# A change to a kernel

A Trainium2 kernel in Tile. Each change is traced through the code before it is run; then its result is given, and at the end why.

## The inputs

From the reference program:

~~~python
D_MODEL = 1024
BATCH = 1
SEQ = 1024
DEPTH = 1
MIX_WIDTH = D_MODEL
MLSTM_WIDTH = D_MODEL // 2
MLSTM_HEADS = 4
MLSTM_HEAD_DIM = MLSTM_WIDTH // MLSTM_HEADS
CHUNK = 64
CONV_WIDTH = 4
POOL_WIDTH = MIX_WIDTH - MLSTM_WIDTH
POOL_WINDOWS = (2, 4, 8, 16)
POOL_GROUP = POOL_WIDTH // len(POOL_WINDOWS)
N_IN = 4 * MLSTM_WIDTH + 2 * MLSTM_HEADS + POOL_WIDTH
MEM_LEN = 256
XATTN_HEADS = 4
XATTN_HEAD_DIM = D_MODEL // XATTN_HEADS
N_EXPERTS = 16
N_GROUPS = 4
EXPERTS_PER_GROUP = N_EXPERTS // N_GROUPS
TOP_K = 2
D_EXPERT = D_MODEL // 4
MOE_BLOCK = 128
DEEPNORM_ALPHA = (2 * DEPTH) ** 0.25
DEEPNORM_BETA = (8 * DEPTH) ** -0.25
LN_EPS = 1e-5
kernel_name = "hybrid_mlstm_pool_memxattn_groupmoe_deepnorm"
_drawn_inputs = setup_inputs
def setup_inputs(seed: int = 0) -> dict:
    key = jax.random.key(seed)
    ks = jax.random.split(key, 24)
    f32 = jnp.float32
    D, L_ = D_MODEL, DEPTH
    beta = DEEPNORM_BETA
    nrm = lambda k, shape, s: jax.random.normal(k, shape, f32) * s
    col_scale = jnp.asarray(np.concatenate([
        np.ones(2 * MLSTM_WIDTH), np.full(MLSTM_WIDTH, beta), np.ones(MLSTM_WIDTH + 2 * MLSTM_HEADS),
        np.full(POOL_WIDTH, beta)]).astype(np.float32))
    kv_scale = jnp.asarray(np.concatenate([np.ones(D), np.full(D, beta)]).astype(np.float32))
    return {
        "x": nrm(ks[0], (BATCH, SEQ, D), 1.0),
        "mem": nrm(ks[1], (BATCH, MEM_LEN, D), 1.0),
        "w_in": nrm(ks[2], (L_, D, N_IN), D ** -0.5) * col_scale,
        "b_i": nrm(ks[3], (L_, MLSTM_HEADS), 0.1),
        "b_f": jnp.linspace(3.0, 6.0, MLSTM_HEADS, dtype=f32)[None, :] + nrm(ks[4], (L_, MLSTM_HEADS), 0.1),
        "conv_qk": nrm(ks[5], (L_, CONV_WIDTH, 2 * MLSTM_WIDTH), CONV_WIDTH ** -0.5),
        "head_norm_g": 1.0 + nrm(ks[6], (L_, MLSTM_WIDTH), 0.05),
        "pool_w": nrm(ks[7], (L_, len(POOL_WINDOWS), POOL_GROUP, POOL_GROUP), POOL_GROUP ** -0.5),
        "pool_scale": 1.0 + nrm(ks[8], (L_, POOL_WIDTH), 0.1),
        "w_mix_out": nrm(ks[9], (L_, MIX_WIDTH, D), MIX_WIDTH ** -0.5 * beta),
        "ln_mix_g": 1.0 + nrm(ks[10], (L_, D), 0.05),
        "ln_mix_b": nrm(ks[11], (L_, D), 0.02),
        "w_xq": nrm(ks[12], (L_, D, D), D ** -0.5),
        "w_xkv": nrm(ks[13], (L_, D, 2 * D), D ** -0.5) * kv_scale,
        "w_xo": nrm(ks[14], (L_, D, D), D ** -0.5 * beta),
        "ln_x_g": 1.0 + nrm(ks[15], (L_, D), 0.05),
        "ln_x_b": nrm(ks[16], (L_, D), 0.02),
        "router_w": nrm(ks[17], (D, N_EXPERTS), D ** -0.5),
        "router_bias": nrm(ks[18], (N_EXPERTS,), 0.01),
        "w_gate": nrm(ks[19], (L_, N_EXPERTS, D, D_EXPERT), D ** -0.5 * beta),
        "w_up": nrm(ks[20], (L_, N_EXPERTS, D, D_EXPERT), D ** -0.5 * beta),
        "w_down": nrm(ks[21], (L_, N_EXPERTS, D_EXPERT, D), D_EXPERT ** -0.5 * beta),
        "ln_moe_g": 1.0 + nrm(ks[22], (L_, D), 0.05),
        "ln_moe_b": nrm(ks[23], (L_, D), 0.02),
    }
def setup_inputs(seed=0):
    import zlib
    import numpy as np
    out = dict(_drawn_inputs(seed))
    spreads = {}
    factors = {'b_i': 174.604,
     'head_norm_g': 4.965,
     'pool_scale': 2.95,
     'router_bias': 3.05,
     'ln_moe_b': 2.913}
    for name, (base, spread) in spreads.items():
        noise = np.random.default_rng([zlib.crc32(name.encode()), seed]).standard_normal(out[name].shape)
        drawn = base * np.exp(spread * noise) if base else spread * noise
        out[name] = __import__('jax').numpy.asarray(drawn.astype(out[name].dtype))
    for name, factor in factors.items():
        out[name] = (out[name] * factor).astype(out[name].dtype)
    return out
~~~

## The kernel

This version passes the check below. Parts that the changes do not touch are left out, as marked.

~~~python
import math
from contextlib import ExitStack
import concourse.bass as bass
import concourse.tile as tile
from concourse import mybir
from concourse.masks import make_identity
from concourse._compat import with_exitstack
F32 = mybir.dt.float32
F32R = mybir.dt.float32r
I32 = mybir.dt.int32
U32 = mybir.dt.uint32
AF = mybir.ActivationFunctionType
ALU = mybir.AluOpType
AX = mybir.AxisListType
P = 128
D = 1024
T = 1024
NT = T // P
NK = D // P
H = 4
M = 256
NE = 16
FE = 256
L = 128
NC = T // L
ALPHA = 2.0 ** 0.25
EPS = 1e-5
# ... lines 28 to 37 left out
def trunk_kernel(ctx: ExitStack, tc: tile.TileContext, a, out, dbg=None):
    nc = tc.nc
    vec, act, pool, pe, sp = nc.vector, nc.scalar, nc.gpsimd, nc.tensor, nc.sync
    const = ctx.enter_context(tc.tile_pool(name="const", bufs=1))
    slabs = ctx.enter_context(tc.tile_pool(name="slabs", bufs=NSLAB))
    work = ctx.enter_context(tc.tile_pool(name="work", bufs=NW4))
    lnp = ctx.enter_context(tc.tile_pool(name="lnp", bufs=1))
    tiny = ctx.enter_context(tc.tile_pool(name="tiny", bufs=2))
    tiny1 = ctx.enter_context(tc.tile_pool(name="tiny1", bufs=1))
    ps_mm = ctx.enter_context(tc.tile_pool(name="ps_mm", bufs=3, space=bass.MemoryType.PSUM))
    ps_sm = ctx.enter_context(tc.tile_pool(name="ps_sm", bufs=2, space=bass.MemoryType.PSUM))
    dram = ctx.enter_context(tc.tile_pool(name="dram", bufs=1, space=bass.MemoryType.DRAM))
    def slab_r(name):
        return slabs.tile([P, SLAB], F32R, tag="S", name=name)
    def slab_f(name):
        return slabs.tile([P, SLAB], F32, tag="S", name=name)
    def w4(name, dtype=F32):
        return work.tile([P, W4], dtype, tag="w4", name=name)
    def mm(name):
        return ps_mm.tile([P, 1024], F32, tag="mm", name=name)
    def sm(name):
        return ps_sm.tile([P, 512], F32, tag="sm", name=name)
    def split(hi, lo, src, sub=vec):
        act.activation(hi, src, AF.Copy)
        sub.tensor_tensor(lo, src, hi.bitcast(F32), op=ALU.subtract)
    def mm3(ps, lhi, llo, rhi, rlo, first, last):
# ... lines 64 to 70 stand in the diff
            b = zB_order[len(zB_w)]
            raw = w4(f"wbr{b}")
            sp.dma_start(raw[:, :1024], a["wB"][b])
# ... lines 74 to 86 stand in the diff
        xr = w4(f"xr{j}")
        sp.dma_start(xr[:, :T], a["xT"][j])
        wr = w4(f"war{j}")
        sp.dma_start(wr[:, :1032], a["wA"][j])
        s = slab_r(f"xs{j}")
        split(s[:, :1024], s[:, 1024:2048], xr[:, :T])
        xs.append(s)
        s = slab_r(f"was{j}")
        split(s[:, :1032], s[:, 1032:2064], wr[:, :1032])
        was.append(s)
    def xhi(j, lo, n):
        return xs[j][:, lo:lo + n]
    def xlo(j, lo, n):
        return xs[j][:, 1024 + lo:1024 + lo + n]
    ident = const.tile([P, P], F32, name="ident")
    make_identity(nc, ident)
    mhalf = const.tile([P, 4], F32, name="mhalf")
    pool.memset(mhalf, -0.5)
# ... lines 105 to 108 left out
    ii = w4("ii", I32)[:, :P]
# ... lines 110 to 118 left out
    tok1 = const.tile([P, NT], F32, name="tok1")
    vec.tensor_scalar(tok1, ii[:, :NT], 1.0, None, op0=ALU.add)
# ... lines 121 to 126 left out
    vec.tensor_tensor(pe16, pe16, ip, op=ALU.add)
    esel = const.tile([P, NE], F32, name="esel")
    vec.tensor_scalar(esel, iota16, pe16, None, op0=ALU.is_equal)
    rc16 = const.tile([P, 16], F32, name="rc16")
    vec.tensor_scalar(rc16, iota16, 1.0, None, op0=ALU.add)
# ... lines 132 to 134 left out
    gd = dram.tile([2, 32, L], F32, name="gd")
# ... lines 136 to 142 left out
    psc = const.tile([P, 4], F32, name="psc")
# ... lines 144 to 152 left out
    def va(c):
        return vs[c // 4][:, (c % 4) * 516:(c % 4 + 1) * 516].rearrange("p (h e) -> p h e", h=H)
# ... lines 155 to 159 left out
    def zA_mms(ps, t, j):
        for q in range(3):
            o = q * 344
            dst = ps[0][:, q * 512:q * 512 + 344] if q < 2 else ps[1][:, :344]
# ... lines 164 to 200 left out
    act.activation(afg, afg, AF.Exp, scale=-1.0)
    act.activation(lsp, afg, AF.Ln, bias=1.0)
    vec.scalar_tensor_tensor(lsp, fgt, 0.0, lsp, op0=ALU.min, op1=ALU.subtract)
    z32, bb, aa, cm = c32("z32"), c32("bb"), c32("aa"), c32("cm")
    vec.memset(z32, 0.0)
    vec.tensor_tensor_scan(bb, lsp, z32, 0.0, op0=ALU.add, op1=ALU.add)
    vec.tensor_tensor(aa, igt, bb, op=ALU.subtract)
    vec.tensor_tensor_scan(cm, aa, aa, -BIG, op0=ALU.max, op1=ALU.max)
    mrow_ps = sm("mrow_ps")
    pe.transpose(mrow_ps[:1, :32], cm[:, 127:128], ident[:32, :32])
    pe.transpose(mrow_ps[:1, 32:64], bb[:, 127:128], ident[:32, :32])
    mab = const.tile([1, 2, NC, H], F32, name="mab")
    vec.tensor_copy(mab[:, :, :, :].rearrange("p a c h -> p (a c h)"), mrow_ps[:1, :64])
    mch = const.tile([1, NC + 1, H], F32, name="mch")
    vec.memset(mch[:, 0, :], 0.0)
    for h in range(H):
        vec.tensor_tensor_scan(mch[:, 1:, h], mab[:, 0, :, h], mab[:, 1, :, h], 0.0, op0=ALU.max, op1=ALU.add)
    mpT = sm("mpT")
    pe.transpose(mpT[:32, :1], mch[:, :NC, :].rearrange("p c h -> p (c h)"), ident[:1, :1])
    mprev, gmx, ngl = c32("mprev", 1), c32("gmx"), c32("ngl", 1)
    vec.tensor_copy(mprev, mpT[:32, :1])
    vec.tensor_scalar(gmx, cm, mprev, None, op0=ALU.max)
    vec.tensor_scalar(ngl, gmx[:, 127:128], -1.0, None, op0=ALU.mult)
    emt, intr, wst, sot = c32("emt"), c32("intr"), c32("wst"), c32("sot", 1)
    vec.tensor_tensor(emt, bb, gmx, op=ALU.add)
    act.activation(intr, gmx, AF.Exp, bias=mprev, scale=-1.0)
    act.activation(emt, emt, AF.Exp, scale=-1.0)
    act.activation(wst, aa, AF.Exp, bias=ngl)
    act.activation(sot, mprev, AF.Exp, bias=ngl)
    sp.dma_start(gd[0], gmx)
    sp.dma_start(gd[1], intr)
    sp.dma_start(sod[0, :], sot)
    sob = const.tile([P, NC, H], F32, name="sob")
    sp.dma_start(sob[:, :, :].rearrange("p c h -> p (c h)"), sod[0, :].partition_broadcast(P))
    cT = sm("cT")
    for n, src in enumerate((aa, wst, emt)):
        pe.transpose(cT[:, n * 32:(n + 1) * 32], src, ident[:32, :32])
    acol = const.tile([P, NC, H], F32, name="acol")
    wcol = const.tile([P, NC, H], F32, name="wcol")
    ecol = const.tile([P, NC, H], F32, name="ecol")
    for n, dst in enumerate((acol, wcol)):
        vec.tensor_copy(dst[:, :, :].rearrange("p c h -> p (c h)"), cT[:, n * 32:(n + 1) * 32])
    vec.tensor_scalar(ecol[:, :, :].rearrange("p c h -> p (c h)"), cT[:, 64:96], math.sqrt(L), None, op0=ALU.mult)
    qs = [slab_f(f"qs{i}") for i in range(2)]
    ks = [slab_f(f"ks{i}") for i in range(2)]
    def qv(c):
# ... lines 247 to 254 stand in the diff
        pool.memset(zt[:, :3], 0.0)
        act.activation(zt[:, 3:1027], ps, AF.Copy)
        vec.tensor_scalar(cv[:, :1024], zt[:, 3:1027], cw[:, b, 3:4], None, op0=ALU.mult)
        for j in (2, 1, 0):
            vec.scalar_tensor_tensor(cv[:, :1024], zt[:, j:j + 1024], cw[:, b, j:j + 1], cv[:, :1024], op0=ALU.mult, op1=ALU.add)
        act.activation(zt[:, :1024], cv[:, :1024], AF.Sigmoid)
        dst = qs if b < 4 else ks
# ... lines 262 to 267 stand in the diff
        s = slab_r(name)
        split(s[:, :1024], s[:, 1024:2048], raw[:, :1024])
        return s
    def token_product(ps, xT_, w, j0=0, j1=NK):
        for j in range(j0, j1):
            for o in (0, 512):
                mm3(ps[:, o:o + 512], xT_[:, j * P:(j + 1) * P], xT_[:, 1024 + j * P:1024 + (j + 1) * P],
                    w[j][:, o:o + 512], w[j][:, 1024 + o:1024 + o + 512], j == 0, j == NK - 1)
    def transposed(src, name):
        ps = mm(f"tp_{name}")
        for j in range(NK):
            pe.transpose(ps[:, j * P:(j + 1) * P], src[:, j * P:(j + 1) * P], ident)
        return ps
    def transposed_parts(src, name):
        ps = transposed(src, name)
        s = slab_r(f"T_{name}")
        split(s[:, :1024], s[:, 1024:2048], ps[:, :])
        return s
    def paired(name):
        held = []
        def row(t):
            while len(held) <= t // 2:
                held.append(slab_f(f"{name}{len(held)}"))
            return held[t // 2][:, (t % 2) * 1024:(t % 2) * 1024 + 1024]
        return row
    def ln_load(g, b):
        gt, bt = lnp.tile([P, D], F32, tag="lg", name=g), lnp.tile([P, D], F32, tag="lb", name=b)
        sp.dma_start(gt, a[g].partition_broadcast(P))
        sp.dma_start(bt, a[b].partition_broadcast(P))
        return gt, bt
    def layer_norm(x, gb, name, mode):
        mv = tiny.tile([P, 2], F32, tag="mv", name=f"mv_{name}")
        sc = tiny.tile([P, 1], F32, tag="sc", name=f"sc_{name}")
        nb = tiny.tile([P, 1], F32, tag="nb", name=f"nb_{name}")
        if mode == "act":
            sq = slab_f(f"sq_{name}")[:, :D]
            act.activation(sq, x, AF.Copy, accum_out=mv[:, :1])
            vec.tensor_scalar(mv[:, :1], mv[:, :1], 1.0 / D, None, op0=ALU.mult)
            vec.tensor_scalar(nb, mv[:, :1], -1.0, None, op0=ALU.mult)
            act.activation(sq, x, AF.Square, bias=nb, accum_out=mv[:, 1:2])
            vec.tensor_scalar(sc, mv[:, 1:2], 1.0 / D, EPS, op0=ALU.mult, op1=ALU.add)
        else:
            st = tiny.tile([P, 2, 6], F32, tag="st", name=f"st_{name}")
            for k in range(2):
                vec.bn_stats(st[:, k, :], x[:, k * 512:k * 512 + 512])
            vec.bn_aggr(mv, st)
            vec.tensor_scalar(sc, mv[:, 1:2], EPS, None, op0=ALU.add)
        pool.tensor_tensor(sc, sc, mhalf[:, :1], op=ALU.pow)
        if mode == "vec":
            vec.scalar_tensor_tensor(x, x, mv[:, :1], gb[0], op0=ALU.subtract, op1=ALU.mult)
            vec.scalar_tensor_tensor(x, x, sc, gb[1], op0=ALU.mult, op1=ALU.add)
        else:
            vec.scalar_tensor_tensor(nb, mv[:, :1], -1.0, sc, op0=ALU.mult, op1=ALU.mult)
# ... lines 321 to 473 stand in the diff
        return kvs[b // 4][:, o:o + n]
    As = [slab_r(f"As{j}") for j in range(NK)]
    wqs = []
    def wq_prep():
        if len(wqs) < 8:
            wqs.append(weight(a["wxqT"][len(wqs)], f"wq{len(wqs)}"))
    def kv_unit(b):
        s = wks[b]
        ps = sm(f"kvps{b}")
        for j in range(NK):
            o = (j % 4) * 256
            mm3(ps[:, :M], s[:, j * P:(j + 1) * P], s[:, 1024 + j * P:1024 + (j + 1) * P],
                ms[j // 4][:, o:o + M], ms[j // 4][:, 1024 + o:1024 + o + M], j == 0, j == NK - 1)
        split(kvp(b, 0, 0, M), kvp(b, 1, 0, M), ps[:, :M])
    for b in range(16):
        if len(wks) < 16:
            kv_prep()
        else:
            wq_prep()
        kv_unit(b)
    for h in range(H):
        wq_prep()
        wq_prep()
        for j in range(NK):
            if j % 4 == 0:
                pq = mm(f"aps{h}_{j}")
            ps = pq[:, (j % 4) * M:(j % 4 + 1) * M]
            for dc in range(2):
                b = 2 * h + dc
                mm3(ps, wqs[b][:, j * P:(j + 1) * P], wqs[b][:, 1024 + j * P:1024 + (j + 1) * P],
                    kvp(b, 0, 0, M), kvp(b, 1, 0, M), dc == 0, dc == 1)
            split(As[j][:, h * M:(h + 1) * M], As[j][:, 1024 + h * M:1024 + (h + 1) * M], ps)
    pr_ = paired("pss")
    wos = []
    def wo_prep():
        if len(wos) < 8:
            wos.append(weight(a["wxo"][len(wos)], f"wo{len(wos)}"))
    nxt = transposed_parts(x1(0), "x1_0")
    for t in range(NT):
        cur = nxt
        if t + 1 < NT:
            nxt = transposed_parts(x1(t + 1), f"x1_{t + 1}")
        else:
            wo_prep()
            wo_prep()
        ps = mm(f"sc{t}")
        token_product(ps, cur, As)
        nm = tiny.tile([P, 2, H], F32, tag="nm", name=f"nm{t}")
        vec.reduce_max(nm[:, 0, :], ps[:, :].rearrange("p (h m) -> p h m", h=H), axis=AX.X)
        vec.tensor_scalar(nm[:, 0, :], nm[:, 0, :], -1.0 / 16.0, None, op0=ALU.mult)
        pr = pr_(t)
        for h in range(H):
            act.activation(pr[:, h * M:(h + 1) * M], ps[:, h * M:(h + 1) * M], AF.Exp, bias=nm[:, 0, h:h + 1], scale=1.0 / 16.0,
                           accum_out=nm[:, 1, h:h + 1])
        vec.reciprocal(nm[:, 1, :], nm[:, 1, :])
        pr4 = pr.rearrange("p (h m) -> p h m", h=H)
        pool.tensor_tensor(pr4, pr4, nm[:, 1, :, None].to_broadcast([P, H, M]), op=ALU.mult)
    vws = []
    for h in range(H):
        for mc in range(2):
            wo_prep()
            ps = mm(f"vwp{h}_{mc}")
            for dc in range(2):
                b = 8 + 2 * h + dc
                for half in range(2):
                    o = half * 512
                    mm3(ps[:, o:o + 512], kvp(b, 0, mc * P, P), kvp(b, 1, mc * P, P),
                        wos[2 * h + dc][:, o:o + 512], wos[2 * h + dc][:, 1024 + o:1024 + o + 512], dc == 0, dc == 1)
            s = slab_r(f"vws{h}_{mc}")
            split(s[:, :1024], s[:, 1024:2048], ps[:, :])
            vws.append(s)
# ... lines 545 to 550 left out
        return (tiny if tag in ("rs", "ref", "rohs") else tiny1).tile([P, n], dtype, tag=tag, name=name)
    rawbuf, fetched = [], [0]
    experts = {}
    def expert(key, ev):
        src = a["wgu"][bass.ds(ev, 1), :, :].rearrange("o p f -> p (o f)")
        srd = a["wdn"][bass.ds(ev, 1), :, :].rearrange("o p f -> p (o f)")
        wts, bufs = [], {}
# ... lines 558 to 564 left out
        def piece(q, sub=vec):
            raw = bufs[q // 2][:, (q % 2) * 1024:(q % 2 + 1) * 1024]
# ... lines 567 to 651 left out
        vec.scalar_tensor_tensor(cd, kk, float(NE), ef, op0=ALU.mult, op1=ALU.add)
# ... lines 653 to 691 left out
    def split_some(n, upto):
        while n > 0 and splits and order.index(splits[0][0]) <= upto:
            _, piece, done = splits.pop(0)
# ... lines 695 to 706 left out
        vec.tensor_scalar(off, src, 0.0, float(NONE), op0=ALU.is_equal, op1=ALU.mult)
        vec.scalar_tensor_tensor(dst, src, -1.0, off, op0=ALU.add, op1=ALU.add)
    first = {}
# ... lines 710 to 722 left out
        first.update(fc=fc, fe=fe, fei=fei, fcol=fcol)
# ... lines 724 to 733 left out
        first.update(bonus=bonus, bsel=bsel)
# ... lines 735 to 750 left out
        first.update(idx=ixe, gate=gce)
# ... lines 752 to 763 left out
        ps = b_turn(xb, name)
# ... lines 765 to 773 left out
        ps = sm(f"gup{name}")
# ... lines 775 to 782 left out
    def b_fold(hp, name):
        hT = tiny.tile([P, H * 129], F32R, tag="C", name=f"hbT{name}")
# ... lines 785 to 808 left out
    def o_order():
        cps = routes[7]["more"][:, :NE]
        key, keyc, pos, kjnk = tt("key", NE), tt("keyc", 1), tt("pos", 1), tt("kjnk", NE)
        vec.scalar_tensor_tensor(key, cps, 16.0, first["bonus"], op0=ALU.mult, op1=ALU.add)
        vec.scalar_tensor_tensor(kjnk, key, 1.0, esel, op0=ALU.mult, op1=ALU.mult, accum_out=keyc)
        vec.tensor_scalar(kjnk, key, keyc, 0.0, op0=ALU.is_gt, op1=ALU.add, accum_out=pos)
        perm = const.tile([P, NE], F32, name="perm")
        vec.tensor_scalar(perm, iota16, pos, None, op0=ALU.is_equal)
        pbd = w4("pbd")[:, :P]
        vec.tensor_tensor(pbd.rearrange("p (k i) -> p k i", k=8), kmask[:, :, None].to_broadcast([P, 8, NE]),
                          perm[:, None, :].to_broadcast([P, 8, NE]), op=ALU.mult)
        cntp = const.tile([P, 1], F32, name="cntp")
        vec.scalar_tensor_tensor(kjnk, cps, 1.0, esel, op0=ALU.mult, op1=ALU.mult, accum_out=cntp)
        fin.update(perm=perm, pbd=pbd, cntp=cntp, lsum=w4("lsum"))
    def o_sum():
        vec.tensor_tensor(fin["lsum"][:, :2 * P], lists_acc, routes[7]["la"], op=ALU.add)
    def o_lists():
        fin["ips"] = sm("ips")
# ... lines 827 to 835 left out
        fin["gsl"] = const.tile([P, P], F32, name="gsl")
        vec.tensor_copy(fin["gsl"], fin["ips"][:, P:2 * P])
    def o_load():
        for i in order[NEARLY:]:
            add_expert(i, nc.values_load(fin["erow"][:, i:i + 1], engines=SPE, min_val=0, max_val=NE - 1))
    def col(i, k):
        if i < 2 and k == 0:
            return first["idx"][:, i:i + 1], first["gate"][:, i:i + 1]
        r = k * NE + i
        return fin["idx"][:, r:r + 1], fin["gsl"][:, r:r + 1]
# ... lines 846 to 854 stand in the diff
    def p_hi(t):
        S["T", t] = s = slab_r(f"T_p{t}")
        act.activation(s[:, :1024], S["tp", t], AF.Copy)
    def p_lo(t):
        s = S["T", t]
        vec.tensor_tensor(s[:, 1024:2048], S["tp", t], s[:, :1024].bitcast(F32), op=ALU.subtract)
    def xa(t, j):
        if j == 0:
            S["xa", t] = mm(f"xa{t}")
        token_product(S["xa", t], S["T", t], vws, j, j + 1)
    def n_sum(t):
        vec.scalar_tensor_tensor(x2(t), x1(t), ALPHA, S["xa", t], op0=ALU.mult, op1=ALU.add)
    def n_stats(t):
        S["ln", t] = mv, sc, nb = [tiny.tile([P, n], F32, tag=g, name=f"{g}_n2_{t}") for g, n in (("mv", 2), ("sc", 1), ("nb", 1))]
        st = tiny.tile([P, 2, 6], F32, tag="st", name=f"st_n2_{t}")
        for k in range(2):
            vec.bn_stats(st[:, k, :], x2(t)[:, k * 512:k * 512 + 512])
        vec.bn_aggr(mv, st)
        vec.tensor_scalar(sc, mv[:, 1:2], EPS, None, op0=ALU.add)
    def n_scale(t):
        sc = S["ln", t][1]
        pool.tensor_tensor(sc, sc, mhalf[:, :1], op=ALU.pow)
    def n_shift(t):
        mv, sc, nb = S["ln", t]
        vec.scalar_tensor_tensor(nb, mv[:, :1], -1.0, sc, op0=ALU.mult, op1=ALU.mult)
    def n_norm(t):
        mv, sc, nb = S["ln", t]
        act.activation(x2(t), x2(t), AF.Identity, bias=nb, scale=sc)
# ... lines 883 to 885 left out
        vec.tensor_tensor(x2(t), x2(t), gb2[1], op=ALU.add)
    def n_vec(t):
        mv, sc, nb = S["ln", t]
        vec.scalar_tensor_tensor(x2(t), x2(t), mv[:, :1], gb2[0], op0=ALU.subtract, op1=ALU.mult)
        vec.scalar_tensor_tensor(x2(t), x2(t), sc, gb2[1], op0=ALU.mult, op1=ALU.add)
# ... lines 891 to 898 left out
    for t in range(NT):
        B = B0 * t
        end = B + B0
# ... lines 902 to 909 left out
        if t < 6:
# ... lines 911 to 914 left out
            x, lg, group, pick, gate, rank, place, late = (end + o for o in (10.6, 16.3, 18.1, 18.3, 21.3, 24.1, 24.6, 29.3))
        elif t == 6:
            at(end + 0.4, n_vec, t)
            x, lg, group, pick, gate, rank, place, late = (end + o for o in (6.0, 11.0, 12.8, 20.6, 20.7, 22.0, 22.2, 25.5))
        else:
            at(end + 0.4, n_vec, t)
            x, lg, group, pick, gate, rank, place, late = (end + o for o in (5.3, 7.8, 10.8, 11.0, 12.95, 12.9, 13.3, 16.0))
# ... lines 922 to 961 left out
    def e_split(k, eng):
        _, piece, done = first["pieces"][k]
# ... lines 964 to 980 left out
    def eb_hidden(n, j):
        if j == 0:
            S["gup", n] = mm(f"gup{n}")
        b_hidden(S["gup", n][:, :512], experts[f"{blocks[n][0]}"], S["xbT", n], j, j + 1)
    def eb_gate(n):
        S["hb", n] = hb = w4(f"hb{n}")
        act.activation(hb[:, :FE], S["gup", n][:, :FE], AF.Silu if n else AF.Sigmoid)
    def eb_act(n):
        hb, ps = S["hb", n], S["gup", n]
# ... lines 990 to 992 left out
    def eb_flip(n):
        b_flip(S["gup", n][:, 512:], S["hb", n])
    def eb_fold(n):
        S["hT", n] = b_fold(S["gup", n][:, 512:], f"{n}")
    def eb_out(n):
        S["yp", n] = mm(f"yp{n}")
        b_out(S["yp", n], experts[f"{blocks[n][0]}"], S["hT", n])
    def eb_store(n):
        b_store(S["yp", n], *col(*blocks[n]), f"{n}")
# ... lines 1002 to 1004 left out
    for j in range(NK):
        at(E + 0.15 + 0.65 * j, eb_hidden, 0, j)
        at(E + 6.5 + 0.85 * j, eb_hidden, 1, j)
    at(E + 5.8, eb_gate, 0)
    at(E + 10.6, eb_act, 0)
    at(E + 11.4, eb_flip, 0)
    at(E + 11.5, eb_fold, 0)
    at(E + 13.2, eb_out, 0)
    at(E + 15.9, eb_store, 0)
    at(E + 13.0, eb_gate, 1)
    at(E + 13.4, eb_act, 1)
    at(E + 16.1, eb_flip, 1)
# ... lines 1017 to 1025 stand in the diff
        perm, cntp, idx, gsl = fin["perm"], fin["cntp"], fin["idx"], fin["gsl"]
        pps = sm("pps")
        pe.matmul(pps[:NE, NE:NE + 1], perm[:NE, :], ip[:NE, :], start=True, stop=True)
        pe.matmul(pps[:NE, NE + 1:NE + 2], perm[:NE, :], cntp[:NE, :], start=True, stop=True)
        pcol = c16("pcol", 2)
        vec.tensor_copy(pcol, pps[:NE, NE:NE + 2])
        need, thr = c16("need", 8), c16("thr", 8)
        vec.tensor_scalar(thr, iota[:NE, :8], float(P), None, op0=ALU.mult)
        pool.memset(thr[:, :1], BIG)
        pool.affine_select(out=thr[:, 1:2], in_=thr[:, 1:2], pattern=[[0, 1]], compare_op=ALU.is_ge, fill=BIG, base=-NDOUBLE, channel_multiplier=1)
# ... lines 1036 to 1038 left out
        vec.reduce_sum(nrow, need, axis=AX.X)
        vec.tensor_tensor_scan(nscan, need, z8, 0.0, op0=ALU.add, op1=ALU.add)
        xps = sm("xps")
# ... lines 1042 to 1047 left out
        vec.tensor_tensor(ohx, nscan[:, :, None].to_broadcast([NE, 8, NE]), it1[:, None, :].to_broadcast([NE, 8, NE]), op=ALU.is_equal)
# ... lines 1049 to 1052 left out
        lps = sm("lps")
# ... lines 1054 to 1063 left out
    for n in range(2, len(blocks)):
        i, k = blocks[n]
        last = not any(b[0] == i for b in blocks[n + 1:])
        wts = experts[f"{i}"]
        cur = parts
# ... lines 1069 to 1073 left out
        ahead = n if n < 4 else order.index(i) + 1
# ... lines 1075 to 1077 left out
        hT = block_turn(hb, f"{n}")
# ... lines 1079 to 1102 left out
    def z_op(op, t):
        y = ys[t]
        mv, sc, nb = z_tile(t)
        if op == "s":
            st = tiny.tile([P, 2, 6], F32, tag="st", name=f"st_n3_{t}")
# ... lines 1108 to 1144 left out
def kernel(**inputs):
# ... lines 1146 to 1181 left out
    aps = {n: nc.dram_tensor(f"in_{n}", v.shape, mybir.dt.from_np(v.dtype), kind="ExternalInput").ap() for n, v in arrays.items()}
# ... lines 1183 to 1187 left out
~~~

## The check

Each version is built for the chip and then run in the instruction-level simulator with its race detector on. The run must end, and the outputs must be finite and agree with the reference within bounds. A version can fail by a data race, a semaphore race, a deadlock, NaN or inf, wrong values, a read of memory that it has not written, or a refusal by the build. The simulator fills memory that was never written with NaN and refuses most reads of bytes that still belong to an earlier tile. Tile gives a tile its slot at its first write; tiles of one tag take their slots in the order in which the code first writes them, while other ready work may be reordered; a deadlock over slots is found when the kernel is built.

## Change 1, to the kernel above

~~~diff
--- before.py
+++ after.py
@@ -64,7 +64,7 @@
         pe.matmul(ps, lhi, rhi, start=first, stop=False)
         pe.matmul(ps, lhi, rlo, start=False, stop=False)
         pe.matmul(ps, llo, rhi, start=False, stop=last)
-    zB_order = [0, 4, 1, 5, 2, 6, 3, 7, 11, 10, 9, 8]
+    zB_order = [11, 0, 4, 1, 5, 10, 2, 6, 3, 7, 9, 8]
     zB_w = []
     def zB_prep():
         if len(zB_w) < len(zB_order):
@@ -74,13 +74,15 @@
             s = slab_r(f"wb{b}")
             split(s[:, :1024], s[:, 1024:2048], raw[:, :1024])
             zB_w.append(s)
+    def zB_part(ps, n, half, j):
+        s = zB_w[n]
+        mm3(ps[:, half * 512:half * 512 + 512], s[:, j * P:(j + 1) * P], s[:, 1024 + j * P:1024 + (j + 1) * P],
+            xhi(j, half * 512, 512), xlo(j, half * 512, 512), j == 0, j == NK - 1)
     def zB(n):
-        s = zB_w[n]
         ps = mm(f"zB{n}")
         for half in range(2):
             for j in range(NK):
-                mm3(ps[:, half * 512:half * 512 + 512], s[:, j * P:(j + 1) * P], s[:, 1024 + j * P:1024 + (j + 1) * P],
-                    xhi(j, half * 512, 512), xlo(j, half * 512, 512), j == 0, j == NK - 1)
+                zB_part(ps, n, half, j)
         return ps
     xs, was = [], []
     for j in range(NK):
@@ -247,8 +249,7 @@
         return qs[c // 4][:, :2048].rearrange("p (h t) -> p h t", h=H)[:, :, (c % 4) * P:(c % 4 + 1) * P]
     def kv(c):
         return ks[c // 4][:, :2048].rearrange("p (h t) -> p h t", h=H)[:, :, (c % 4) * P:(c % 4 + 1) * P]
-    for n in range(8):
-        zB_prep()
+    def qk_block(n):
         ps = zB(n)
         b = zB_order[n]
         zt, cv = w4(f"zt{b}"), w4(f"cv{b}")
@@ -262,6 +263,48 @@
         for half in range(2):
             pool.tensor_tensor(dst[half][:, (b % 4) * 512:(b % 4 + 1) * 512], zt[:, half * 512:half * 512 + 512],
                                cv[:, half * 512:half * 512 + 512], op=ALU.mult)
+    pwt = lnp.tile([P, D], F32, tag="lg", name="pwt")[:, :512].rearrange("p (g d) -> p g d", g=4)
+    sp.dma_start(pwt, a["pw"])
+    pms = [slab_f(f"pms{i}") for i in range(2)]
+    U = {}
+    def u_copy(g, ps):
+        U[g] = u, wa, wb = w4(f"u{g}"), w4(f"wa{g}"), w4(f"wb{g}")
+        for x in (u, wa, wb):
+            pool.memset(x[:, :16], 0.0)
+        act.activation(u[:, 16:1040], ps, AF.Copy)
+    def u_sums(g):
+        u, wa, wb = U[g]
+        cur, wn = u, (wa, wb)
+        for k in range(g + 1):
+            pool.tensor_tensor(wn[0][:, 16:1040], cur[:, 16:1040], cur[:, 16 - (1 << k):1040 - (1 << k)], op=ALU.add)
+            cur, wn = wn[0], wn[::-1]
+        U[g] = u, cur, wn[0]
+    def u_mean(g):
+        u, cur, pl = U[g]
+        w = 2 << g
+        vec.scalar_tensor_tensor(pl[:, :1024], cur[:, 16:1040], 1.0 / w, u[:, 16:1040], op0=ALU.mult, op1=ALU.subtract)
+        vec.tensor_tensor(cur[:, 16:16 + w], cur[:, 16:16 + w], rc16[:, :w], op=ALU.mult)
+        vec.tensor_tensor(pl[:, :w], cur[:, 16:16 + w], u[:, 16:16 + w], op=ALU.subtract)
+        U[g] = pl
+    def u_product(g, half):
+        pp = sm(f"pp{g}_{half}")
+        pe.matmul(pp, pwt[:, g, :], U[g][:, half * 512:half * 512 + 512], start=True, stop=True)
+        act.activation(pms[half][:, g * 512:g * 512 + 512], pp, AF.Copy, scale=psc[:, g:g + 1])
+    for n in range(10):
+        zB_prep()
+        if zB_order[n] < 8:
+            qk_block(n)
+        else:
+            g = zB_order[n] - 8
+            u_copy(g, zB(n))
+            u_sums(g)
+            u_mean(g)
+        for m, g in ((2, 3), (7, 2)):
+            if n == m:
+                for half in range(2):
+                    u_product(g, half)
+    zB_prep()
+    zB_prep()
     def weight(src, name):
         raw = w4(f"{name}r")
         sp.dma_start(raw[:, :1024], src)
@@ -321,153 +364,241 @@
             act.activation(x, x, AF.Identity, bias=nb, scale=sc)
             pool.tensor_tensor(x, x, gb[0], op=ALU.mult)
             pool.tensor_tensor(x, x, gb[1], op=ALU.add)
-    chunks = {}
     def v4(x):
         return x.rearrange("p (h t) -> p h t", h=H)
     def n_of(x, h):
         o = (h // 2) * 512 + (h % 2) * 129
         return x[:, o:o + 129]
-    def mlstm_1(c):
-        t1, t2 = w4(f"t1_{c}"), w4(f"t2_{c}")
-        chunks[c] = t1, t2
-        gb, kw, qi = t1[:, :512], t1[:, 512:1024], t2[:, :512]
-        sp.dma_start(gb, gd[0, 4 * c:4 * c + 4, :].rearrange("h t -> (h t)").partition_broadcast(P))
+    K = {}
+    def c_load(c):
+        K["t", c] = t1 = w4(f"t1_{c}")
+        sp.dma_start(t1[:, :512], gd[0, 4 * c:4 * c + 4, :].rearrange("h t -> (h t)").partition_broadcast(P))
+        if c in (1, 2):
+            if c == 1:
+                K["early"] = lnp.tile([P, D], F32, tag="lb", name="qi_early")
+            K["qi", c] = K["early"][:, (c - 1) * 512:c * 512]
+        elif c > 2:
+            K["qi", c] = w4(f"qi{c}")[:, :512]
+        if c > 0:
+            sp.dma_start(K["qi", c], gd[1, 4 * c:4 * c + 4, :].rearrange("h t -> (h t)").partition_broadcast(P))
+    def c_mask(c):
+        gb = K["t", c][:, :512]
         pool.affine_select(out=v4(gb), in_=v4(gb), pattern=[[0, H], [1, L]], compare_op=ALU.is_ge, fill=BIG, base=0, channel_multiplier=-1)
+    def c_inter(c):
         if c > 0:
-            sp.dma_start(qi, gd[1, 4 * c:4 * c + 4, :].rearrange("h t -> (h t)").partition_broadcast(P))
-            pool.tensor_tensor(v4(qi), v4(qi), qv(c), op=ALU.mult)
+            pool.tensor_tensor(v4(K["qi", c]), v4(K["qi", c]), qv(c), op=ALU.mult)
+    def c_exp(c):
+        gb = K["t", c][:, :512]
         for h in range(H):
             act.activation(gb[:, h * L:(h + 1) * L], gb[:, h * L:(h + 1) * L], AF.Exp, bias=acol[:, c, h:h + 1], scale=-1.0)
-        sps = sm(f"sps{c}")
+    def c_scores(c):
+        K["sps", c] = sps = sm(f"sps{c}")
         for h in range(H):
             pe.matmul(sps[:, h * L:(h + 1) * L], kv(c)[:, h, :], qv(c)[:, h, :], start=True, stop=True)
-        vec.tensor_tensor(gb, gb, sps, op=ALU.mult)
+    def c_weigh(c):
+        gb = K["t", c][:, :512]
+        vec.tensor_tensor(gb, gb, K["sps", c], op=ALU.mult)
+    def c_turn(c):
         if c < NC - 1:
-            kT = sm(f"kT{c}")
+            K["kT", c] = kT = sm(f"kT{c}")
             for h in range(H):
                 pe.transpose(kT[:, h * L:(h + 1) * L], kv(c)[:, h, :], ident)
-            vec.tensor_tensor(v4(kw), v4(kT[:, :]), wcol[:, c, :, None].to_broadcast([P, H, L]), op=ALU.mult)
-    def mlstm_2(c):
-        t1, t2 = chunks[c]
-        pt, kw, qi, hn = t1[:, :512], t1[:, 512:1024], t2[:, :512], t2[:, 512:1024]
-        nps = mm(f"nps{c}")
+    def c_keys(c):
+        if c < NC - 1:
+            vec.tensor_tensor(v4(K["t", c][:, 512:1024]), v4(K["kT", c][:, :]), wcol[:, c, :, None].to_broadcast([P, H, L]), op=ALU.mult)
+    def c_num(c):
+        K["nps", c] = nps = mm(f"nps{c}")
         for h in range(H):
-            pe.matmul(n_of(nps, h), pt[:, h * L:(h + 1) * L], va(c)[:, h, :], start=True, stop=c == 0)
+            pe.matmul(n_of(nps, h), K["t", c][:, h * L:(h + 1) * L], va(c)[:, h, :], start=True, stop=c == 0)
             if c > 0:
-                pe.matmul(n_of(nps, h), qi[:, h * L:(h + 1) * L], chunks["C"][:, h, :], start=False, stop=True)
+                pe.matmul(n_of(nps, h), K["qi", c][:, h * L:(h + 1) * L], K["C"][:, h, :], start=False, stop=True)
+    def c_up(c):
         if c < NC - 1:
-            ups = mm(f"ups{c}")
+            K["ups", c] = ups = mm(f"ups{c}")
             for h in range(H):
-                pe.matmul(n_of(ups, h), kw[:, h * L:(h + 1) * L], va(c)[:, h, :], start=True, stop=True)
-        den = nps[:, :].rearrange("p (a b) -> p a b", a=2)[:, :, 128:258:129]
-        dr = tiny.tile([P, H], F32, tag="dr", name=f"dr{c}")
+                pe.matmul(n_of(ups, h), K["t", c][:, 512 + h * L:512 + (h + 1) * L], va(c)[:, h, :], start=True, stop=True)
+    def c_abs(c):
+        den = K["nps", c][:, :].rearrange("p (a b) -> p a b", a=2)[:, :, 128:258:129]
+        K["dr", c] = dr = tiny.tile([P, H], F32, tag="dr", name=f"dr{c}")
         act.activation(dr[:, :].rearrange("p (a b) -> p a b", a=2), den, AF.Abs)
+    def c_stats(c):
+        nps, dr = K["nps", c], K["dr", c]
         hst = tiny.tile([P, H, 6], F32, tag="hst", name=f"hst{c}")
-        hmv = tiny.tile([P, H, 2], F32, tag="hmv", name=f"hmv{c}")
+        K["hmv", c] = hmv = tiny.tile([P, H, 2], F32, tag="hmv", name=f"hmv{c}")
+        K["hs", c] = hs = tiny.tile([P, 2, H], F32, tag="hs", name=f"hs{c}")
+        vec.tensor_tensor(dr, dr, ecol[:, c, :], op=ALU.max)
         for h in range(H):
             vec.bn_stats(hst[:, h, :], n_of(nps, h)[:, :128])
+        vec.reciprocal(dr, dr)
         for h in range(H):
             vec.bn_aggr(hmv[:, h, :], hst[:, h, :])
-        vec.tensor_tensor(dr, dr, ecol[:, c, :], op=ALU.max)
-        vec.reciprocal(dr, dr)
-        hs = tiny.tile([P, 2, H], F32, tag="hs", name=f"hs{c}")
         vec.tensor_tensor(hs[:, 1, :], dr, dr, op=ALU.mult)
         vec.tensor_tensor(hs[:, 1, :], hs[:, 1, :], hmv[:, :, 1], op=ALU.mult)
         vec.tensor_scalar(hs[:, 1, :], hs[:, 1, :], EPS, None, op0=ALU.add)
-        pool.tensor_tensor(hs[:, 1, :], hs[:, 1, :], mhalf, op=ALU.pow)
+    def c_pow(c):
+        pool.tensor_tensor(K["hs", c][:, 1, :], K["hs", c][:, 1, :], mhalf, op=ALU.pow)
+    def c_state(c):
         if c < NC - 1:
             cn = tiny.tile([P, H, 129], F32, tag="C", name=f"C{c}")
             for h in range(H):
                 if c == 0:
-                    vec.tensor_copy(cn[:, h, :], n_of(ups, h))
+                    vec.tensor_copy(cn[:, h, :], n_of(K["ups", c], h))
                 else:
-                    vec.scalar_tensor_tensor(cn[:, h, :], chunks["C"][:, h, :], sob[:, c, h:h + 1], n_of(ups, h), op0=ALU.mult, op1=ALU.add)
-            chunks["C"] = cn
-        vec.tensor_tensor(hs[:, 0, :], hs[:, 1, :], dr, op=ALU.mult)
-        vec.scalar_tensor_tensor(hs[:, 1, :], hmv[:, :, 0], -1.0, hs[:, 0, :], op0=ALU.mult, op1=ALU.mult)
+                    vec.scalar_tensor_tensor(cn[:, h, :], K["C"][:, h, :], sob[:, c, h:h + 1], n_of(K["ups", c], h), op0=ALU.mult, op1=ALU.add)
+            K["C"] = cn
+    def c_scale(c):
+        hs = K["hs", c]
+        vec.tensor_tensor(hs[:, 0, :], hs[:, 1, :], K["dr", c], op=ALU.mult)
+        vec.scalar_tensor_tensor(hs[:, 1, :], K["hmv", c][:, :, 0], -1.0, hs[:, 0, :], op0=ALU.mult, op1=ALU.mult)
+    def c_norm(c):
+        hn, hs = K["t", c][:, :512], K["hs", c]
         for h in range(H):
-            act.activation(hn[:, h * L:(h + 1) * L], n_of(nps, h)[:, :128], AF.Identity, bias=hs[:, 1, h:h + 1], scale=hs[:, 0, h:h + 1])
+            act.activation(hn[:, h * L:(h + 1) * L], n_of(K["nps", c], h)[:, :128], AF.Identity, bias=hs[:, 1, h:h + 1], scale=hs[:, 0, h:h + 1])
+    def c_gate(c):
+        hn = K["t", c][:, :512]
         pool.tensor_tensor(hn, hn, go(c), op=ALU.mult)
-    def mlstm_3(c):
-        hn = chunks.pop(c)[1][:, 512:1024]
-        hT = sm(f"hT{c}")
+    def c_flip(c):
+        K["hT", c] = hT = sm(f"hT{c}")
         for h in range(H):
-            pe.transpose(hT[:, h * L:(h + 1) * L], hn[:, h * L:(h + 1) * L], ident)
-        mx = slab_r(f"mx{c}")
-        split(mx[:, :512], mx[:, 1024:1536], hT[:, :])
-        pmv = pms[c // 4][:, :2048].rearrange("p (g t) -> p g t", g=4)[:, :, (c % 4) * P:(c % 4 + 1) * P]
-        split(v4(mx[:, 512:1024]), v4(mx[:, 1536:2048]), pmv)
-        return mx
-    pwt = w4("pwt")[:, :512].rearrange("p (g d) -> p g d", g=4)
-    sp.dma_start(pwt, a["pw"])
-    pms = [slab_f(f"pms{i}") for i in range(2)]
-    pooled = {}
-    def pool_product(g):
-        for half in range(2):
-            pp = sm(f"pp{g}_{half}")
-            pe.matmul(pp, pwt[:, g, :], pooled[g][:, half * 512:half * 512 + 512], start=True, stop=True)
-            act.activation(pms[half][:, g * 512:g * 512 + 512], pp, AF.Copy, scale=psc[:, g:g + 1])
-    for g in (3, 2, 1, 0):
-        w = 2 << g
-        zB_prep()
-        ps = zB(11 - g)
-        u, wa, wb = w4(f"u{g}"), w4(f"wa{g}"), w4(f"wb{g}")
-        for x in (u, wa, wb):
-            pool.memset(x[:, :16], 0.0)
-        act.activation(u[:, 16:1040], ps, AF.Copy)
-        cur, wn = u, (wa, wb)
-        for k in range(g + 1):
-            pool.tensor_tensor(wn[0][:, 16:1040], cur[:, 16:1040], cur[:, 16 - (1 << k):1040 - (1 << k)], op=ALU.add)
-            cur, wn = wn[0], wn[::-1]
-        pl = wn[0]
-        vec.scalar_tensor_tensor(pl[:, :1024], cur[:, 16:1040], 1.0 / w, u[:, 16:1040], op0=ALU.mult, op1=ALU.subtract)
-        vec.tensor_tensor(cur[:, 16:16 + w], cur[:, 16:16 + w], rc16[:, :w], op=ALU.mult)
-        vec.tensor_tensor(pl[:, :w], cur[:, 16:16 + w], u[:, 16:16 + w], op=ALU.subtract)
-        pooled[g] = pl
-        if g < 3:
-            pool_product(g + 1)
-        if g == 2:
-            mlstm_1(0)
-        if g == 1:
-            mlstm_2(0)
-    gb1 = ln_load("g1", "b1")
+            pe.transpose(hT[:, h * L:(h + 1) * L], K["t", c][:, h * L:(h + 1) * L], ident)
+    def c_mixed(c):
+        mx = K["mx", c]
+        split(mx[:, :512], mx[:, 1024:1536], K["hT", c][:, :])
+    def c_pooled(c, g0, g1):
+        if ("mx", c) not in K:
+            K["mx", c] = slab_r(f"mx{c}")
+        mx = K["mx", c]
+        pmv = pms[c // 4][:, :2048].rearrange("p (g t) -> p g t", g=4)[:, g0:g1, (c % 4) * P:(c % 4 + 1) * P]
+        hi, lo = (mx[:, o:o + 512].rearrange("p (g t) -> p g t", g=4)[:, g0:g1, :] for o in (512, 1536))
+        split(hi, lo, pmv)
     x1 = paired("x1s")
-    wms = [weight(a["wmix"][j], f"wm{j}") for j in range(4)]
-    pool_product(0)
-    wms += [weight(a["wmix"][j], f"wm{j}") for j in range(4, NK)]
-    kvs, ms = [], []
-    wks = []
+    wms, gb1 = [], []
+    def w_load(j):
+        K["wmr", j] = raw = w4(f"wm{j}r")
+        sp.dma_start(raw[:, :1024], a["wmix"][j])
+    def w_parts(j):
+        s = slab_r(f"wm{j}")
+        split(s[:, :1024], s[:, 1024:2048], K["wmr", j][:, :1024])
+        wms.append(s)
+    def m_norm_load():
+        gb1.extend(ln_load("g1", "b1"))
+    def m_load(t):
+        K["xt", t] = xt = w4(f"xt{t}")
+        sp.dma_start(xt[:, :D], a["x"][t * P:(t + 1) * P, :])
+    def m_part(t, j, first, last):
+        if first:
+            K["mp", t] = mm(f"mixp{t}")
+        ps, mx = K["mp", t], K["mx", t]
+        for o in (0, 512):
+            mm3(ps[:, o:o + 512], mx[:, j * P:(j + 1) * P], mx[:, 1024 + j * P:1024 + (j + 1) * P],
+                wms[j][:, o:o + 512], wms[j][:, 1024 + o:1024 + o + 512], first, last)
+    def m_sum(t):
+        vec.scalar_tensor_tensor(x1(t), K["xt", t][:, :D], ALPHA, K["mp", t], op0=ALU.mult, op1=ALU.add)
+    def ln_stats(x, name):
+        mv, sc, nb = [tiny.tile([P, n], F32, tag=g, name=f"{g}_{name}") for g, n in (("mv", 2), ("sc", 1), ("nb", 1))]
+        st = tiny.tile([P, 2, 6], F32, tag="st", name=f"st_{name}")
+        for k in range(2):
+            vec.bn_stats(st[:, k, :], x[:, k * 512:k * 512 + 512])
+        vec.bn_aggr(mv, st)
+        vec.tensor_scalar(sc, mv[:, 1:2], EPS, None, op0=ALU.add)
+        return mv, sc, nb
+    def ln_pow(sc):
+        pool.tensor_tensor(sc, sc, mhalf[:, :1], op=ALU.pow)
+    def ln_vec1(x, mv, gb):
+        vec.scalar_tensor_tensor(x, x, mv[:, :1], gb[0], op0=ALU.subtract, op1=ALU.mult)
+    def ln_vec2(x, sc, gb):
+        vec.scalar_tensor_tensor(x, x, sc, gb[1], op0=ALU.mult, op1=ALU.add)
+    def m_stats(t):
+        K["ln", t] = ln_stats(x1(t), f"n1_{t}")
+    kvs, ms, wks = [], [], []
     def kv_prep():
         if len(ms) < 2:
             q = len(ms)
             ms.append(weight(a["memT"][:, q * 1024:(q + 1) * 1024], f"ms{q}"))
         elif len(wks) < 16:
             wks.append(weight(a["wkv"][len(wks)], f"wk{len(wks)}"))
-    prev = None
-    for i in range(NC + 1):
-        if prev is not None:
-            t = i - 1
-            xt = w4(f"xt{t}")
-            sp.dma_start(xt[:, :D], a["x"][t * P:(t + 1) * P, :])
-            ps = mm(f"mixp{t}")
-        nxt = mlstm_3(i) if i < NC else None
-        if i + 1 < NC:
-            mlstm_1(i + 1)
-        if prev is not None:
-            token_product(ps, prev, wms, 0, 4)
-        if i + 1 < NC:
-            mlstm_2(i + 1)
-        if i >= NC - 1:
-            kv_prep()
-            kv_prep()
-        if prev is not None:
-            token_product(ps, prev, wms, 4, 8)
-            xx = x1(t)
-            vec.scalar_tensor_tensor(xx, xt[:, :D], ALPHA, ps[:, :], op0=ALU.mult, op1=ALU.add)
-            layer_norm(xx, gb1, f"n1_{t}", "vec")
-            if dbg:
-                dbg("x1", t, xx)
-        prev = nxt
+    agenda = []
+    def at(time, fn, *args):
+        agenda.append((time, len(agenda), fn, args))
+    def run_agenda():
+        with tc.manual_schedule():
+            for _, _, fn, args in sorted(agenda, key=lambda e: e[:2]):
+                fn(*args)
+        agenda.clear()
+    def zu(n, half, j):
+        if (half, j) == (0, 0):
+            K["zu", n] = mm(f"zB{n}")
+        zB_part(K["zu", n], n, half, j)
+    def zu_copy(n):
+        u_copy(zB_order[n] - 8, K["zu", n])
+    for j in range(NK):
+        at(0.65 * j, zu, 10, 0, j)
+        at(5.2 + 0.65 * j, zu, 10, 1, j)
+        at(11.8 + 0.65 * j, zu, 11, 0, j)
+        at(18.9 + 0.65 * j, zu, 11, 1, j)
+    for g, n, o in ((1, 10, 10.45), (0, 11, 26.9)):
+        at(o, zu_copy, n)
+        at(o + 0.2, u_sums, g)
+        at(o + (5.6 if g else 3.4), u_mean, g)
+        for half in range(2):
+            at(19.0 + 0.1 * half if g else 36.2 + 0.1 * half, u_product, g, half)
+    for j in range(NK):
+        at((14.0, 17.9, 18.0, 20.5, 21.5, 22.5, 23.5, 24.5)[j], w_load, j)
+        at(20.2 + 1.2 * j, w_parts, j)
+    at(37.0, m_norm_load)
+    MT = [31.0, 47.4]
+    while len(MT) < NC + 1:
+        MT.append(MT[-1] + 14.9)
+    for c in range(NC):
+        if c == 0:
+            q = dict(load=-6.0, mask=-3.0, exp=8.0, sps=10.45, kT=10.5, weigh=12.0, keys=12.1, num=15.0, up=15.1, st=16.35, state=17.2,
+                     pow=17.5, scale=18.3, norm=18.6, gate=20.0, flip=30.0, mixed=30.1, pooled=25.0)
+        elif c == 1:
+            q = dict(load=8.0, mask=11.0, exp=13.0, sps=18.6, kT=18.7, weigh=20.0, keys=20.1, num=27.0, up=27.1, st=28.3, state=29.5,
+                     pow=29.8, scale=30.6, norm=30.9, gate=32.5, flip=MT[0] + 9.2, mixed=MT[0] + 9.7, pooled=MT[0] + 8.0)
+        else:
+            A, B = (MT[c - 3] if c > 2 else 22.4), MT[c - 2]
+            q = dict(load=A - 3.0 if c > 2 else 20.0, mask=A + 3.5, exp=A + 5.0, sps=A + 7.9, kT=A + 8.0, weigh=A + 8.8, keys=A + 9.3,
+                     num=B + 2.6, up=B + 2.7, st=B + 5.45, state=B + 7.0, pow=B + 7.5, scale=B + 8.7, norm=B + 8.8, gate=B + 10.3,
+                     flip=MT[c - 1] + 9.2, mixed=MT[c - 1] + 9.7, pooled=MT[c - 1] + 5.0)
+        at(q["load"], c_load, c)
+        at(q["mask"], c_mask, c)
+        at(q["mask"] + 0.1, c_inter, c)
+        at(q["exp"], c_exp, c)
+        at(q["sps"], c_scores, c)
+        at(q["kT"], c_turn, c)
+        at(q["weigh"], c_weigh, c)
+        at(q["keys"], c_keys, c)
+        at(q["num"], c_num, c)
+        at(q["up"], c_up, c)
+        at(q["st"] - 0.1, c_abs, c)
+        at(q["st"], c_stats, c)
+        at(q["state"], c_state, c)
+        at(q["pow"], c_pow, c)
+        at(q["scale"], c_scale, c)
+        at(q["norm"], c_norm, c)
+        at(q["gate"], c_gate, c)
+        at(q["flip"], c_flip, c)
+        at(q["mixed"], c_mixed, c)
+        if c == 0:
+            at(q["pooled"], c_pooled, 0, 1, 4)
+            at(38.2, c_pooled, 0, 0, 1)
+        else:
+            at(q["pooled"], c_pooled, c, 0, 4)
+    for t in range(NT):
+        for n, o in enumerate((0.0, 1.3, 5.3, 6.6, 9.15, 10.9, 12.2, 13.5)):
+            j = (0, 1, 2, 3, 7, 6, 5, 4)[n]
+            at(MT[t] + o, m_part, t, j, n == 0, n == 7)
+        end = MT[t + 1]
+        at(MT[t] + 6.0, m_load, t)
+        at(end + 0.1, m_sum, t)
+        at(end + 0.2, m_stats, t)
+        at(end + 0.3, lambda t=t: ln_pow(K["ln", t][1]))
+        at(end + 0.4, lambda t=t: ln_vec1(x1(t), K["ln", t][0], gb1))
+        at(end + 0.5, lambda t=t: ln_vec2(x1(t), K["ln", t][1], gb1))
+    for n in range(8):
+        at(MT[6] + 1.0 + 3.7 * n, kv_prep)
+    run_agenda()
     kvs += [slab_r(f"kvs{i}") for i in range(4)]
     def kvp(b, part, lo, n):
         o = (b % 4) * 512 + part * 256 + lo
@@ -846,9 +977,6 @@
     blocks = [(0, 0), (1, 0), (0, 1), (1, 1)] + [(i, k) for i in order[2:] for k in range(2 if i < NDOUBLE else 1)]
     def o_gather():
         gathered.extend(block_gather(col(*blocks[n])[0]) for n in (2, 3))
-    agenda = []
-    def at(time, fn, *args):
-        agenda.append((time, len(agenda), fn, args))
     S = {}
     def p_turn(t):
         S["tp", t] = transposed(pr_(t), f"p_{t}")
@@ -1017,9 +1145,7 @@
     at(E + 17.2, eb_fold, 1)
     at(E + 19.0, eb_out, 1)
     at(E + 21.8, eb_store, 1)
-    with tc.manual_schedule():
-        for _, _, fn, args in sorted(agenda, key=lambda e: e[:2]):
-            fn(*args)
+    run_agenda()
     def extra_blocks():
         def c16(name, n=NE, dtype=F32):
             return const.tile([NE, n], dtype, name=name)
~~~

### Trace

1. The hunks, in the diff's order.
 - `zB_order` is permuted; `zB_part` is split out of `zB` (tag `mm`, slabs `wb*`, `xs`).
 - The qk loop becomes `qk_block`, run over `range(10)` with two pooling groups mixed in; `pwt` moves to `lnp` tag `lg`; two further `zB_prep` calls follow.
 - `mlstm_1/2/3`, the pool loop and the mix loop become `c_*`, `u_*`, `w_*`, `m_*` functions run by time under `tc.manual_schedule()`; tags `w4`, `sm`, `mm`, `S`, `lb`, `lg` and the tiny tags are touched.
 - `kv_prep` is called eight times in the agenda, in place of four calls.
 - `agenda`/`at` move up; the later agenda uses `run_agenda()`.

2. `zB_order = [11, 0, 4, 1, 5, 10, 2, 6, 3, 7, 9, 8]`. The trips n=0..9 take blocks 11,0,4,1,5,10,2,6,3,7, so all eight qk blocks are done. Group 3 is made at n=0 and read by `u_product` at n=2; group 2 is made at n=5 and read at n=7. Indices 10 and 11 are blocks 9 and 8, groups 1 and 0, matching `((1, 10, 10.45), (0, 11, 26.9))`. The names agree.

3. Is `mx` created before use and filled before the product? For c=0, `c_pooled(0,1,4)` at 25.0 creates it, `c_mixed` is at 30.1, and `m_part(0,0)` is at 31.0. Group 0 arrives by `c_pooled(0,0,1)` at 38.2, after `u_product(0)` at 36.2, and its reader j=4 is the last of the order (0,1,2,3,7,6,5,4), at 44.5. For c=1, pooled 39.0, mixed 40.7, read from 47.4. For c≥2, pooled is MT[c-1]+5.0 and mixed MT[c-1]+9.7, before MT[c]. Every byte has a writer first.

4. Do `lg` and `lb`, with one slot each, turn over legally? `pwt` is last read at 36.3 and `qi_early` by `c_num(2)` at 31.0+2.6 = 33.6. `m_norm_load` comes at 37.0, after both. Closed.

5. PSUM tag `mm`, three slots. zB10 lives 0–10.45; zB11 11.8–26.9; nps0 and ups0 start at 15.0 and 15.1: three. Then nps1/ups1 27.0–30.9, mixp0 from 31.0, nps2/ups2 from 33.6: three. At MT[t+1], mixp of t and t+1 overlap, while nps is only taken 2.6 later. It fits.

6. PSUM tag `sm`, two slots. sps1 at 18.6 and kT1 at 18.7 are read at 20.0 and 20.1, yet `u_product(1, 0)` takes a third tile at 19.0. Does that lock? TensorE would wait there for `c_weigh(1)` on VectorE. That needs `c_exp(1)` (ACT, 13.0) and sps1, both earlier on their engines, and no VectorE work between waits for a later TensorE instruction. Queue by queue there is no cycle. Whether the manual schedule demands a free slot in global order is not printed; this stays only a possible fault. Other spots fit: flip at +9.2 follows weigh at +8.8.

7. Tag `w4`: the peak is at 28.0 with t1_0, t1_1, t1_2, wm7r, u0, wa0, wb0, t1_3, qi3 = 9. NW4 is left out. The load on SP would wait for `w_parts(7)` or the flip at 30.0, neither of which depends on SP work behind it. No queue cycle appears.

8. Tag `S`, after the agenda. `kv_prep` runs eight times: two `ms`, six `wks` (before: two and two). The unchanged loop `if len(wks) < 16: kv_prep() else: wq_prep()` therefore fills `wks` in trips b=0..9, and trips b=10..15 make six `wqs`. Before, fourteen trips filled `wks` and two made `wqs`.

9. Then h=0 calls `wq_prep()` twice, giving wq0..wq7, all eight, before the first `split(As[j]...)`. Before the change only wq0..wq3 existed there. Slots go to first writes in code order, so the eight `wqs` take slots ahead of As0. What lives when As7 is first written in h=0?
 - `x1`: four slabs, read later by `transposed_parts(x1(...))` and `n_sum`.
 - `kvs`: four; 0 and 1 are read by later h, 2 and 3 by the `vwp` products.
 - `wqs`: eight; wq0 and wq1 are still read for j=7, the rest by later h.
 - `As`: eight, each filled one quarter and read later.
 The sum is 24 live slabs. The previous order needed 4+4+4+8 = 20.

10. Can NSLAB, which is left out, be 24? A slab needs at least 2064 fp32 (`s[:, 1032:2064]`, vs `516 * 4`) = 8256 bytes per partition. 24 × 8256 = 198144. `lnp` adds two tiles of 4096 = 8192, making 206336. The Trainium skill's SBUF page gives 224 KiB per partition, about 208 KiB = 212992 bytes usable after DMA scratch. 6656 bytes would remain. A `w4` tile is at least 1040 × 4 = 4160, and `u`, `wa`, `wb` alone must live together: 12480. So 24 slabs never fit. Even against 229376 bytes, the seven `w4` tiles that the former pool loop holds (`pwt`, t1, t2, one `pl`, u, wa, wb = 29120) give 235456. NSLAB is below 24; with 29120 for `w4`, 8192 for `lnp` and 4128 for tag `C`, 171552 remains, which is 20 slabs.

11. Can a release come earlier? wq0 and wq1 release only after their last read in h=0, j=7. The transfer of that product into As7 needs As7's slot; already the second half of the `As` tiles finds none. The `pq` tile that j shares is freed only by those splits, and only three `mm` slots exist, so h=1, which would release further tiles, cannot run ahead. wq2..wq7 wait for h=1..3, whose writes go to the same missing `As` slabs. The `wks` and `ms` slabs are gone by then and do not help. The wait closes on itself.

12. Slabs within the agenda, briefly: at MT[7]+8.3 wm0..wm3 are already released by the last m_parts, so the preps there have room. `S`, `at`, and `run_agenda` are consistent, and `agenda.clear()` keeps the second run clean.

13. Weighing: the `sm` overlap of step 6 and `w4` peak of step 7 are only possible faults, and both would also be slot deadlocks. The slab shortage of steps 8–11 holds on every schedule: 24 live `S` tiles against at most 23, most likely 20. The forecast is a slot deadlock found when the kernel is built.

Verdict before the run: it deadlocks (chance of passing: 6 in 100).

### Result

The version deadlocked.

~~~text
DeadlockException: Deadlock detected!
Tile g3_8110 (needed by I-8112, InstDMACopy from kernel.py::338) is waiting for a slot of tag 'lg' of pool 'lnp' (bufs=1); all of that tag's slots are held by g2_4480.
Tile b3_8111 (needed by I-8113, InstDMACopy from kernel.py::339) is waiting for a slot of tag 'lb' of pool 'lnp' (bufs=1); all of that tag's slots are held by b2_4481.
Tile wo6r_4406 (needed by I-4407, InstDMACopy from kernel.py::310) is waiting for a slot of tag 'w4' of pool 'work' (bufs=6); all of that tag's slots are held by wo0r_4254, wo1r_4259, wo2r_4322, wo3r_4343, wo4r_4364, wo5r_4385.
Tile As4_2958 (needed by I-3524, InstActivation from kernel.py::61) is waiting for a slot of tag 'S' of pool 'slabs' (bufs=20); all of that tag's slots are held by As0_2954, As1_2955, As2_2956, As3_2957, kvs0_2950, kvs1_2951, kvs2_2952, kvs3_2953, wq0_3284, wq1_3316, wq2_3348, wq3_3380, wq4_3412, wq5_3444, wq6_3476, wq7_3481, x1s0_2098, x1s1_2383, x1s2_2658, x1s3_2860.
Tile aps3_0_3682 (needed by I-3683, InstMatmult from kernel.py::64) is waiting for a slot of tag 'mm' of pool 'ps_mm' (bufs=3); all of that tag's slots are held by aps0_4_3517, aps1_4_3583, aps2_4_3649.
If the tiles on a line above must be live at the same time, raise bufs= for their tag or give some of them another tag.
  line 1310, in kernel: with tile.TileContext(nc, schedule_with_timeline_sim=True) as tc:
~~~

## Trying a fix

Steps 8 to 11 found it: tag 'S' has bufs=20, and As4 waits while As0 to As3, kvs0 to kvs3, wq0 to wq7 and x1s0 to x1s3 hold all 20. The repair must stop the key/value loop at two wqs; the eight earlier kv_prep calls can stay.

~~~diff
--- before.py
+++ after.py
@@ -620,5 +620,5 @@
         if len(wks) < 16:
             kv_prep()
-        else:
+        elif len(wqs) < 2:
             wq_prep()
         kv_unit(b)
~~~

Trips b=10 and b=11 now make wq0 and wq1, and h=0 adds wq2 and wq3. Its live slabs are then 4 x1, 4 kvs, 4 wqs and 8 As: exactly 20. Later heads write two wqs after two were last read. The build had already placed wq7, so the agenda's slots seem sound. A race or wrong value in the new agenda, which the build stopped short of testing, is the remaining risk. Chance of passing: 85 in 100.

The patched version passed the check.

The run confirms that capping the loop at two `wqs` clears the deadlock and the whole check; the patched version was not run on a chip. It cures the fault for the check and keeps all eight early `kv_prep` calls, giving up only the early preparation of wq2 to wq7. The forecast's "exactly 20" is too high for h=0: As6's first write finds 19 live, As7's 18. "Later heads" are h=1 and h=2; h=3 writes no `wqs`. "Must stop the key/value loop at two wqs" is too strict: two is the count that the kernel had before the change, but a loop that made none would also leave the `As` tiles their slots, because the two `wq_prep()` calls of each head would make the two `wqs` that this head reads.

## Why change 1 failed

The deciding rule comes from the check's description: tiles of one tag are first written in code order, so every `wqs` slab made before `As` takes its slot first. Before the change, fourteen trips of `for b in range(16)` went to `wks` and only two to `wqs`. wq0 and wq1 stay held likely because j=5 writes the PSUM bank that j=4's `split` must first read, and Tile serializes a same-bank pair of two engines within a tile.

On a chip. The build stops while the instructions are being ordered, so no program exists and nothing reaches a chip.

The trace in hindsight. Steps 8 and 9 decided it: the shifted prep count puts wq0 to wq7 before `As`.

Step 9 is false in "wq0 and wq1 are still read for j=7" at As7's first write: that write reads j=7's finished product, so both have had their last read and 22 slabs are live then, not 24. Its 20 for the previous order has the same slip, and step 13 repeats the 24; 22 is still above 20.

Step 11 is false in "h=1, which would release further tiles, cannot run ahead": aps1_4 and aps2_4 are held and aps3_0 waits, so aps1_0 and aps2_0 had been freed. It also says h=1..3 write "the same missing `As` slabs"; As0 to As3 were held.

Step 10 is false in "the seven `w4` tiles that the former pool loop holds": bufs=6. Six give 231296, still above 229376; its 20 slabs match the message.

Steps 6 and 7 left doubts. The patched version passed with the agenda unchanged, which settles both.

To carry over. When a change moves calls of a counted prep helper such as `kv_prep` or alters how many of them come before a point, rerun every later loop that branches on that counter, and recount the slabs live at the first write of each tile that follows.
